# A change to a kernel

A Trainium2 kernel in raw Bass. Each change is traced through the code before it is run; then its result is given, and at the end why.

## The inputs

From the reference program:

~~~python
D_MODEL = 1024
BATCH = 1
SEQ = 256
DEPTH = 2
DEC_BATCH = 1
DEC_SEQ = 512
PAST_LEN = 128
GRID_W = 64
N_MIXERS = 2
EXPAND = 2
BRANCH_WIDTH = EXPAND * D_MODEL
SSD_HEAD_DIM = 64
SSD_HEADS = BRANCH_WIDTH // SSD_HEAD_DIM
SSD_GROUPS = 4
SSD_STATE = 128
SSD_CONV = 5
SSD_CHUNK = 128
SSD_CONV_DIM = BRANCH_WIDTH + 2 * SSD_GROUPS * SSD_STATE
NA_HEAD_DIM = 64
NA_HEADS = BRANCH_WIDTH // NA_HEAD_DIM
NA_KH = 8
NA_KW = 16
MEM_TOKENS = 256
MEM_HEADS = 4
MEM_HEAD_DIM = D_MODEL // MEM_HEADS
MEM_WIDTH = MEM_HEADS * MEM_HEAD_DIM
MIX_WIDTH = BRANCH_WIDTH + MEM_WIDTH
SSD_IN = MIX_WIDTH + SSD_CONV_DIM + 2 * SSD_HEADS + MEM_WIDTH
NA_IN = MIX_WIDTH + 3 * BRANCH_WIDTH + MEM_WIDTH
N_SSD_LAYERS = (DEPTH + 1) // 2
N_NA_LAYERS = DEPTH // 2
EPS = 1e-6
kernel_name = 'hybrid_ssd_natten_memory_encoder'
_drawn_inputs = setup_inputs
def setup_inputs(seed: int = 0) -> dict:
    key = jax.random.key(seed)
    ks = jax.random.split(key, 20)
    f32 = jnp.float32
    def nrm(k, shape, scale):
        return jax.random.normal(k, shape, f32) * scale
    def dt_bias(k):
        dt = jnp.exp(jax.random.uniform(k, (N_SSD_LAYERS, SSD_HEADS), f32,
                                        np.log(1e-3), np.log(1e-1)))
        return dt + jnp.log(-jnp.expm1(-dt))
    def a_log(k):
        return jnp.log(jax.random.uniform(k, (N_SSD_LAYERS, SSD_HEADS), f32, 1.0, 16.0))
    return {
        'x_prompt': nrm(ks[0], (BATCH, SEQ, D_MODEL), 1.0),
        'x_sample': nrm(ks[1], (DEC_BATCH, DEC_SEQ, D_MODEL), 1.0),
        'mem_prompt': nrm(ks[2], (BATCH, MEM_TOKENS, D_MODEL), 1.0),
        'mem_sample': nrm(ks[3], (DEC_BATCH, MEM_TOKENS, D_MODEL), 1.0),
        'pre_g': 1.0 + nrm(ks[4], (DEPTH, D_MODEL), 0.02),
        'post_g': 1.0 + nrm(ks[5], (DEPTH, D_MODEL), 0.02),
        'mem_g': 1.0 + nrm(ks[6], (DEPTH, D_MODEL), 0.02),
        'w_mem_kv': nrm(ks[7], (DEPTH, D_MODEL, 2 * MEM_WIDTH), D_MODEL ** -0.5),
        'w_out': nrm(ks[8], (DEPTH, MIX_WIDTH, D_MODEL), MIX_WIDTH ** -0.5),
        'ssd_w_in': nrm(ks[9], (N_SSD_LAYERS, D_MODEL, SSD_IN), D_MODEL ** -0.5),
        'ssd_conv_w': nrm(ks[10], (N_SSD_LAYERS, SSD_CONV, SSD_CONV_DIM), SSD_CONV ** -0.5),
        'ssd_conv_b': nrm(ks[11], (N_SSD_LAYERS, SSD_CONV_DIM), 0.02),
        'ssd_dt_bias_f': dt_bias(ks[12]),
        'ssd_dt_bias_b': dt_bias(ks[13]),
        'ssd_a_log_f': a_log(ks[14]),
        'ssd_a_log_b': a_log(ks[15]),
        'ssd_d': 1.0 + nrm(ks[16], (N_SSD_LAYERS, SSD_HEADS), 0.02),
        'ssd_norm_g': 1.0 + nrm(ks[17], (N_SSD_LAYERS, BRANCH_WIDTH), 0.02),
        'na_w_in': nrm(ks[18], (N_NA_LAYERS, D_MODEL, NA_IN), D_MODEL ** -0.5),
        'na_rpb': nrm(ks[19], (N_NA_LAYERS, NA_HEADS, 2 * NA_KH - 1, 2 * NA_KW - 1), 0.1),
    }
def setup_inputs(seed=0):
    import zlib
    import numpy as np
    out = dict(_drawn_inputs(seed))
    spreads = {}
    factors = {'mem_g': 8.0, 'ssd_d': 14.027, 'ssd_norm_g': 8.413, 'na_rpb': 22.668}
    for name, (base, spread) in spreads.items():
        noise = np.random.default_rng([zlib.crc32(name.encode()), seed]).standard_normal(out[name].shape)
        drawn = base * np.exp(spread * noise) if base else spread * noise
        out[name] = jnp.asarray(drawn.astype(out[name].dtype))
    for name, factor in factors.items():
        out[name] = (out[name] * factor).astype(out[name].dtype)
    return out
~~~

## The kernel

This version passes the check below. Parts that the changes do not touch are left out, as marked.

~~~python
from contextlib import ExitStack
import concourse.bass as bass
from concourse import mybir
P = 128
D = 1024
KC = D // P
NP_, NS = 256, 512
T = NP_ + NS
NT = T // P
MIX = 3072
INNER = 2048
CONV = 3072
HEADS = 32
# ... lines 14 to 20 left out
SPAN = [(0, NP_), (NP_, T)]
# ... lines 22 to 24 left out
    def __init__(self, start=0):
        self.base, self.k, self.start, self.per = 0, start, start, None
    def enter(self, i, per):
        self.at, self.per, self.base = self.k, per, i * per
    def leave(self, trips):
        assert self.k - self.at == self.per, (self.k - self.at, self.per)
        self.k, self.base = self.at + self.per * trips, 0
    def next(self):
        self.k += 1
# ... lines 34 to 36 left out
class Chain:
    def __init__(self, eng, sem, start=0):
        self.eng, self.sem, self.n = eng, sem, Count(start)
# ... lines 40 to 43 left out
    def wait(self, value=None):
        self.eng.wait_ge(self.sem, self.n.value if value is None else value)
    def link(self, ins):
        self.add(ins)
        self.wait()
def encoder_kernel(nc, x_prompt, x_sample, mem_prompt, mem_sample, pre_g, post_g, mem_g, w_mem_kv, w_out,
# ... lines 50 to 52 left out
    with ctx:
        ctx.enter_context(nc.allow_non_contiguous_dma(reason="small constants"))
        def sb(name, shape, dt=F32):
            return ctx.enter_context(nc.sbuf_tensor(name, shape, dt))
        def sem(name):
            return ctx.enter_context(nc.semaphore(name))
        Hh, Hl = sb("Hh", [P, KC, T], F32R), sb("Hl", [P, KC, T], F32R)
        Wraw = sb("Wraw", [P, 2, 1024])
        Wh, Wl = sb("Wh", [P, 2, 1024], F32R), sb("Wl", [P, 2, 1024], F32R)
        Mh, Ml = sb("Mh", [P, 2, T], F32R), sb("Ml", [P, 2, T], F32R)
        acc = sb("acc", [P, NT, D])
        ident, mask_u, mask_l, ones = (sb(n, [P, P]) for n in ("ident", "mask_u", "mask_l", "ones"))
# ... lines 65 to 83 stand in the diff
                kw = {names[i]: dims[i] for i in range(1, len(dims))}
                return v.rearrange(f"p ({' '.join(names)}) -> p {' '.join(names)}", **kw)
        def dram(name, shape):
            return nc.dram_tensor(name, shape, F32, kind="Internal").ap()
        x1_dram = dram("x1_dram", [T, D])
# ... lines 89 to 93 left out
        raw_landed = [sem("raw_landed0"), sem("raw_landed1")]
        w_ready, unit_done = sem("w_ready"), sem("unit_done")
        half_done, dense_free = sem("half_done"), sem("dense_free")
        out_done, out_added = sem("out_done"), sem("out_added")
        mix_ready = sem("mix_ready")
        passed = sem("passed")
        dve_c, act_c, pool_c = sem("dve_c"), sem("act_c"), sem("pool_c")
        U = {k: Count() for k in ("sp", "pool", "pe", "act", "dve")}
        HF, HD = ({k: Count() for k in ("pe", "act", "dve")} for _ in range(2))
        OF, OD = ({k: Count() for k in ("pe", "dve", "sp")} for _ in range(2))
        MX = {k: Count() for k in ("pe", "dve")}
        CH = {"dve": Count(), "act": Count(), "pool": Count()}
# ... lines 106 to 116 left out
        def load_f(sp, w, col):
            load_unit(sp, w.rearrange("(k p) c -> p k c", p=P)[:, :, col], KC)
        def load_out(sp, layer, rows):
            w = w_out[layer, rows, :].rearrange("(k p) c -> p k c", p=P)
            for h in range(2):
                load_unit(sp, w[:, :, h * 512:(h + 1) * 512], 2)
        def split_unit(pool):
            u, c = U["pool"], CH["pool"]
            s = u.k % 2
            pool.wait_ge(raw_landed[s], u.base * 8 + 16 * (u.k // 2 + 1))
            pool.wait_ge(unit_done, u.value + 1)
            settle(pool)
            pool.tensor_scalar(Wh[:, s, :], Wraw[:, s, :], 1.0, 1.0, ALU.mult, ALU.mult).then_inc(pool_c, 1)
            c.next()
            pool.wait_ge(pool_c, c.value)
            pool.tensor_tensor(Wl[:, s, :], Wraw[:, s, :], Wh[:, s, :].bitcast(F32), ALU.subtract)\
                .then_inc(w_ready, 1)
# ... lines 134 to 141 stand in the diff
            wl = Wl[:, s, :].rearrange("p (k c) -> p k c", k=KC)
# ... lines 143 to 149 stand in the diff
                if t1 == spans[-1][1]:
                    mm.then_inc(unit_done, units)
                else:
                    mm.then_inc(half_done, 1)
                    hd.next()
            for _ in range(units):
                u.next()
        def act_take(act, fns, units=1):
            u, h, hd = U["act"], HF["act"], HD["act"]
            for n, fn in enumerate(fns):
                if n < len(fns) - 1:
                    act.wait_ge(half_done, hd.value + 1)
                    hd.next()
                else:
                    for _ in range(units):
                        u.next()
                    act.wait_ge(unit_done, u.value + 2)
                fn(DB[h.k % 2]).then_inc(dense_free, 1)
                h.next()
        def take_spans(act, dst, func=ACT.Copy, scale=1.0):
            act_take(act, [lambda b: act.activation(dst[:, 0:NP_], b[:, 0:NP_], func, scale=scale),
                           lambda b: act.activation(dst[:, NP_:T], b[:, 0:NS], func, scale=scale)])
# ... lines 172 to 193 left out
        def dve_out(dve):
            u, o, od = U["dve"], OF["dve"], OD["dve"]
            for half in range(2):
                u.next()
                for i in range(NT):
                    dst = acc[:, i, half * 512:(half + 1) * 512]
                    if i < NT - 1:
                        od.next()
                        dve.wait_ge(out_done, od.value)
                    else:
                        dve.wait_ge(unit_done, u.value + 2)
                    dve.tensor_tensor(dst, A[4 + o.k % 2][:, :], dst, ALU.add).then_inc(out_added, 1)
                    o.next()
        def loop(eng, trips, counts):
            class L:
                def __enter__(s):
                    s.l = eng.Fori(0, trips)
                    i = s.l.__enter__()
                    for c, per in counts:
                        c.enter(i, per)
                    return i
                def __exit__(s, *a):
                    r = s.l.__exit__(*a)
                    if a[0] is None:
                        for c, _ in counts:
                            c.leave(trips)
                    return r
            return L()
        def setup():
            with nc.Block() as block:
                @block.gpsimd
                def _(pool):
# ... lines 226 to 232 left out
                    c.add(pool.affine_select(out=ident[:, :], in_=ident[:, :], compare_op=ALU.not_equal, fill=1.0,
                                             base=0, pattern=[[-1, P]], channel_multiplier=1))
                    c.add(pool.affine_select(out=mask_u[:, :], in_=mask_u[:, :], compare_op=ALU.is_ge, fill=0.0,
                                             base=0, pattern=[[1, P]], channel_multiplier=-1))
                    c.link(pool.affine_select(out=mask_l[:, :], in_=mask_l[:, :], compare_op=ALU.is_ge, fill=0.0,
                                              base=0, pattern=[[-1, P]], channel_multiplier=1))
                @block.tensor
                def _(pe):
                    pe.sem_inc(unit_done, 2)
                @block.scalar
                def _(act):
                    act.sem_inc(dense_free, 2)
                @block.vector
# ... lines 246 to 307 stand in the diff
            def __call__(self, H, k, i):
                return H[:, k, i * P:(i + 1) * P]
        class ByColumn:
            def rows(self, i):
                return 4 if i < 2 else 8
            def __call__(self, H, k, i):
# ... lines 314 to 341 stand in the diff
            where = InOrder() if L == 0 else ByColumn()
            def timed(x, q, out):
                if L == 0:
                    return x
# ... lines 346 to 380 stand in the diff
                        sp.dma_start(macc_dram.rearrange("(i p) c -> p i c", p=P), acc[:, :, :])\
                            .then_inc(stored, 16)
                        sp.wait_ge(stored, 16)
# ... lines 384 to 531 stand in the diff
            xtok = r(2, NT, P)
            xw = r(2, NT, P)
            bT, cT = r(T), r(T)
# ... lines 535 to 545 left out
            sd = btok[:, 0, 0:NT]
# ... lines 547 to 586 left out
            def evicted(dense):
                return half0 + 2 * (dense + 1) + 2
            def evicted_z(n):
                return evicted(dense_index(n) + (n < LAST) + group_unit(n))
            def out_unit(n):
                return unit0 + unit_index(n) + (n < LAST) + group_unit(n) + 1
            with nc.Block() as block:
# ... lines 594 to 957 left out
                def _(pe):
# ... lines 959 to 1003 left out
                    for n in range(PAIRS):
# ... lines 1005 to 1042 left out
                        if out_in(n):
                            pe_out(pe)
                    pe_out(pe)
                    pe.wait_ge(mix_ready, MX["pe"].value)
                    pe.wait_ge(sq_summed, PAIRS)
# ... lines 1048 to 1056 stand in the diff
            B = [(0, 0, 256, NP_ + 128, NP_ + 64, 0, 3), (0, 256, 256, NP_ + 256, NP_ + 192, 0, 4),
                 (1, 0, 192, NP_, NP_, 256, 2), (1, 192, 192, NP_ + 384, NP_ + 320, 448, 5),
                 (2, 0, 160, 0, 0, 640, 0), (2, 160, 160, 128, 96, 800, 1)]
            S_AT = [0, 256, 512, 704, 896, 1056]
            NSC, NM = 1216, 960
            PTS = [(0, 0, 128, 1), (0, 128, 128, 3), (1, 0, 128, 3), (1, 128, 128, 4),
# ... lines 1063 to 1067 left out
            PT = r(2, 12, P)
            nmx, nmax, sums, rinv = (r(NT, 2) for _ in range(4))
            (bm_ready, scored, max_ready, prob_ready, prob_normed, p_turned, pT_ready, pv_done,
             v_turned, v_taken, gated, hi_ready) = (
                sem("n_" + x) for x in (
# ... lines 1073 to 1083 left out
            with nc.Block() as block:
                @block.sync
                def _(sp):
                    def step(n, a, prev):
# ... lines 1088 to 1100 left out
                        if a == 0 and prev:
                            load_out(sp, 1, bass.ds(n * P - 256, 256))
                    steps(sp, [(U["sp"], 10)], step, lambda: load_out(sp, 1, slice(14 * P, 16 * P)))
                @block.gpsimd
# ... lines 1105 to 1110 stand in the diff
                                                  pattern=[[col, n], [0, rows]], channel_multiplier=part))
                    bound(0, 32, 8, 7, 8, -1)
# ... lines 1113 to 1121 left out
                    def biases(n, a, prev):
                        pool.wait_ge(bias_landed[a], (n - a) * 32 + 64)
                        if prev:
                            pool.wait_ge(max_ready, n * 2)
# ... lines 1126 to 1260 left out
                def _(pe):
# ... lines 1262 to 1266 left out
                    def score(n):
# ... lines 1268 to 1270 left out
                        for b, (bk, c0, w, q0, k0, _, _) in enumerate(B):
                            for h in range(2):
# ... lines 1273 to 1275 left out
                                if b == len(B) - 1:
                                    mm.then_inc(scored, 1)
                    def turn_p(n):
                        for h in range(2):
                            pe.wait_ge(prob_normed, n * 2 + (h + 1))
                            for j, (b, k0, w, _) in enumerate(PTS):
                                at = S_AT[b] + k0
                                mm = pe.transpose(A[3 * h + j // 4][0:w, (j % 4) * P:(j % 4 + 1) * P],
                                                  Sb[:, h, at:at + w], ident[:, :])
                            mm.then_inc(p_turned, 1)
                    def apply_v(n):
                        pe.wait_ge(pT_ready, n * 2 + 2)
                        for b, blk in enumerate(B):
                            o = blk[6]
# ... lines 1290 to 1299 stand in the diff
                        pe_dense(pe)
                        pe_dense(pe)
# ... lines 1302 to 1308 left out
                        if prev:
                            if a == 0:
                                pe_out(pe)
                            pe.wait_ge(gated, n)
                        score(n)
                    def end():
                        turn_p(15)
                        apply_v(15)
# ... lines 1317 to 1324 stand in the diff
            landed, res_landed, summed, squared, rooted, done, stored = (
                sem(n + x) for x in ("landed", "res_landed", "summed", "squared", "rooted", "done", "stored"))
            with nc.Block() as block:
                @block.sync
                def _(sp):
                    sp.dma_start(gain, post_g[L:L + 1, :].broadcast_to([P, D])).then_inc(landed, 16)
                    if L == 0:
                        sp.dma_start(macc, macc_dram.rearrange("(i p) c -> p i c", p=P)).then_inc(landed, 16)
# ... lines 1333 to 1347 left out
                def _(dve):
                    c = chain(dve, "dve")
                    if L == 0:
                        dve.wait_ge(landed, 32)
                        for i in range(NT):
                            dve.scalar_tensor_tensor(acc[:, i, :], acc[:, i, :], rssd[:, i:i + 1], macc[:, i, :],
                                                     ALU.mult, ALU.add).then_inc(summed, 1)
                    dve.wait_ge(landed, 16)
# ... lines 1356 to 1358 left out
                    for i in range(NT):
                        c.link(dve.scalar_tensor_tensor(acc[:, i, :], acc[:, i, :], rr[:, i:i + 1], gain,
                                                        ALU.mult, ALU.mult))
                        dve.tensor_tensor(acc[:, i, :], acc[:, i, :], res[:, i, :], ALU.add).then_inc(done, 1)
                @block.scalar
                def _(act):
                    for i in range(NT):
# ... lines 1366 to 1368 left out
                            act.wait_ge(squared, i)
                        act.activation(junk, acc[:, i, :], ACT.Square, accum_out=ss[:, i:i + 1]).then_inc(squared, 1)
# ... lines 1371 to 1382 stand in the diff
_OUTS = [(1, NP_, D), (1, NS, D)]
# ... lines 1384 to 1398 left out
~~~

## The check

Each version is built for the chip and then run in the instruction-level simulator with its race detector on. The run must end, and the outputs must be finite and agree with the reference within bounds. A version can fail by a data race, a semaphore race, a deadlock, NaN or inf, wrong values, a read of memory that it has not written, or a refusal by the build. The simulator fills memory that was never written with NaN and refuses most reads of bytes that still belong to an earlier tile.

## Change 1, to the kernel above

~~~diff
--- before.py
+++ after.py
@@ -65,19 +65,20 @@
         eps = sb("eps", [P, 1])
         rssd = sb("rssd", [P, NT])
         NR = 25032
-        R = sb("R", [P, NR])
+        phases = iter(range(9))
         bank = [ctx.enter_context(nc.psum_tensor(f"bank{i}", [P, 512], F32)) for i in range(8)]
         DB, A = bank[0:2], bank[2:8]
         class Region:
-            def __init__(self):
-                self.at = 0
+            def __init__(self, phase, size=NR):
+                self.at, self.size = 0, size
+                self.R = phase.enter_context(nc.sbuf_tensor(f"R{next(phases)}", [P, size], F32))
             def __call__(self, *dims):
                 n = 1
                 for d in dims:
                     n *= d
-                v = R[:, self.at:self.at + n]
+                v = self.R[:, self.at:self.at + n]
                 self.at += n
-                assert self.at <= NR, self.at
+                assert self.at <= self.size, self.at
                 if len(dims) == 1:
                     return v
                 names = "abcd"[:len(dims)]
@@ -134,8 +135,9 @@
             u.next()
         def settle(eng):
             eng.sem_inc(passed, 1)
-        def pe_dense(pe, spans=SPAN, units=1):
+        def pe_dense(pe, spans=SPAN, units=1, H=None):
             u, h, hd = U["pe"], HF["pe"], HD["pe"]
+            hh, hl = H or (Hh, Hl)
             s = u.k % 2
             pe.wait_ge(w_ready, u.value + 3)
             wh = Wh[:, s, :].rearrange("p (k c) -> p k c", k=KC)
@@ -143,7 +145,7 @@
             for t0, t1 in spans:
                 pe.wait_ge(dense_free, h.value + 1)
                 for k in range(KC):
-                    for i, (w, x) in enumerate(((wh, Hh), (wh, Hl), (wl, Hh))):
+                    for i, (w, x) in enumerate(((wh, hh), (wh, hl), (wl, hh))):
                         mm = pe.matmul(DB[h.k % 2][:, 0:t1 - t0], w[:, k, :], x[:, k, t0:t1],
                                        start=(k == 0 and i == 0), stop=(k == KC - 1 and i == 2))
                 h.next()
@@ -246,62 +248,60 @@
                 def _(dve):
                     dve.sem_inc(out_added, 2)
         class Norm:
-            def __init__(self, name, tiles, gain, where, xn, small, h_free):
-                self.tiles, self.gain, self.where, self.xn, self.h_free = tiles, gain, where, xn, h_free
+            def __init__(self, name, tiles, gain, where, xn, small, H=None):
+                self.tiles, self.gain, self.where, self.xn, self.H = tiles, gain, where, xn, H or (Hh, Hl)
                 self.ss, self.sd, self.r = small
                 self.sums, self.roots, self.normed, self.turned, self.hi, self.lo = (
                     sem(f"{name}_{x}") for x in ("sums", "roots", "normed", "turned", "hi", "lo"))
-            def act(self, act, ready=None, junk=None):
+            def act_sums(self, act, junk, ready=None, then=None):
                 n = len(self.tiles)
                 for i, x in enumerate(self.tiles):
                     if ready is not None:
-                        ready(act, i)
+                        ready(i)
                     if i:
                         act.wait_ge(self.sums, i)
                     act.activation(junk, x, ACT.Square, accum_out=self.ss[:, i:i + 1]).then_inc(self.sums, 1)
+                    if then is not None:
+                        then(i)
                 act.wait_ge(self.sums, n)
                 act.activation(self.sd[:, 0:n], self.ss[:, 0:n], ACT.Sqrt, scale=1.0 / D, bias=eps[:, 0:1])\
                     .then_inc(self.roots, 1)
-                self.h_free(act)
-                for i in range(n):
-                    for half in range(2):
-                        act.wait_ge(self.turned, 2 * i + half + 1)
-                        k = slice(4 * half, 4 * half + 4)
-                        act.activation(self.where(Hh, k, i), self.src(i, half), ACT.Copy).then_inc(self.hi, 1)
+            def act_turned(self, act, i):
+                for half in range(2):
+                    act.wait_ge(self.turned, 2 * i + half + 1)
+                    k = slice(4 * half, 4 * half + 4)
+                    act.activation(self.where(self.H[0], k, i), self.src(i, half), ACT.Copy).then_inc(self.hi, 1)
             def src(self, i, half):
                 b = A[(2 * i + half) % 4][:, :]
                 if self.where.rows is None or self.where.rows(i) is None:
                     return b.rearrange("p (k t) -> p k t", k=4)
                 return b.rearrange("p (k r c) -> p k r c", k=4, r=2)
-            def dve(self, dve, c):
+            def dve_roots(self, dve, c):
                 n = len(self.tiles)
                 dve.wait_ge(self.roots, 1)
                 c.link(dve.reciprocal(self.r[:, 0:n], self.sd[:, 0:n]))
-                def lo(i):
-                    for half in range(2):
-                        k = slice(4 * half, 4 * half + 4)
-                        dve.wait_ge(self.hi, 2 * i + half + 1)
-                        dve.tensor_tensor(self.where(Hl, k, i), self.src(i, half),
-                                          self.where(Hh, k, i).bitcast(F32), ALU.subtract).then_inc(self.lo, 1)
-                for i in range(n):
-                    if i >= 2:
-                        dve.wait_ge(self.turned, 2 * (i - 1))
-                    dve.scalar_tensor_tensor(self.xn[i % 2], self.tiles[i], self.r[:, i:i + 1], self.gain,
-                                             ALU.mult, ALU.mult).then_inc(self.normed, 1)
-                    if i >= 1:
-                        lo(i - 1)
-                lo(n - 1)
-            def pe(self, pe):
-                for i in range(len(self.tiles)):
-                    pe.wait_ge(self.normed, i + 1)
-                    for half in range(2):
-                        if 2 * i + half >= 4:
-                            pe.wait_ge(self.lo, 2 * i + half - 3)
-                        for k in range(4):
-                            kk = 4 * half + k
-                            mm = pe.transpose(A[(2 * i + half) % 4][:, k * P:(k + 1) * P],
-                                              self.xn[i % 2][:, kk * P:(kk + 1) * P], ident[:, :])
-                        mm.then_inc(self.turned, 1)
+            def dve_normed(self, dve, i):
+                if i >= 2:
+                    dve.wait_ge(self.turned, 2 * (i - 1))
+                dve.scalar_tensor_tensor(self.xn[i % 2], self.tiles[i], self.r[:, i:i + 1], self.gain,
+                                         ALU.mult, ALU.mult).then_inc(self.normed, 1)
+            def dve_low(self, dve, i):
+                for half in range(2):
+                    k = slice(4 * half, 4 * half + 4)
+                    dve.wait_ge(self.hi, 2 * i + half + 1)
+                    dve.tensor_tensor(self.where(self.H[1], k, i), self.src(i, half),
+                                      self.where(self.H[0], k, i).bitcast(F32), ALU.subtract).then_inc(self.lo, 1)
+            def pe(self, pe, i):
+                pe.wait_ge(self.normed, i + 1)
+                for half in range(2):
+                    if 2 * i + half >= 4:
+                        pe.wait_ge(self.lo, 2 * i + half - 3)
+                    for k in range(4):
+                        kk = 4 * half + k
+                        mm = pe.transpose(A[(2 * i + half) % 4][:, k * P:(k + 1) * P],
+                                          self.xn[i % 2][:, kk * P:(kk + 1) * P], ident[:, :])
+                    mm.then_inc(self.turned, 1)
+            def pe_end(self, pe):
                 pe.wait_ge(self.lo, 2 * len(self.tiles))
         class InOrder:
             rows = None
@@ -314,28 +314,30 @@
                 t0, t1 = SPAN[0] if i < 2 else SPAN[1]
                 r, i = (4, i) if i < 2 else (8, i - 2)
                 return H[:, k, t0:t1].rearrange("p k (c r) -> p k r c", r=r)[:, :, 2 * i:2 * i + 2, :]
-        def memory_phase(L):
+        def memory_phase(phase, L):
             w_in = (ssd_w_in if L == 0 else na_w_in)[0]
             q_col, z_col = (S_Q if L == 0 else N_QM), INNER
             wkv = w_mem_kv[L]
-            r = Region()
+            r = Region(phase, NR - 2 * KC * 512)
             kT, vtok = r(8, 512), r(4, D)
-            gm, gp = r(D), r(D)
             xn = [r(D), r(D)]
-            junk = xn[0]
+            gain = r(D)
             small = [r(10) for _ in range(3)]
+            nmax, psum_, pinv = r(NT), r(NT), r(NT)
             mem = r(4, D)
-            vF = [r(512), r(512)]
-            qm, zm = mem[:, 0:2, 0:T], mem[:, 2:4, 0:T]
-            prob, pT, vh = r(NT, 256), r(2, T), r(4, 256)
-            gated = r(2, T)
-            nmax, psum_, pinv = r(NT), r(NT), r(NT)
+            vF = [mem[:, 2, 0:512], mem[:, 3, 0:512]]
+            with ExitStack() as kv_only:
+                Mem_h, Mem_l = (kv_only.enter_context(nc.sbuf_tensor(f"Mem_{x}{L}", [P, KC, 512], F32R)) for x in "hl")
+            heads = ExitStack()
+            qm, zm, pT, gated = (heads.enter_context(nc.sbuf_tensor(f"{x}{L}", [P, 2, T], F32))[:, :, :]
+                                 for x in ("qm", "zm", "pT", "gated"))
+            prob = heads.enter_context(nc.sbuf_tensor(f"prob{L}", [P, NT, 256], F32))
             n = f"m{L}_"
-            in_landed = [sem(f"{n}landed{i}") for i in range(4)]
+            mem_landed = [sem(f"{n}mem_landed{i}") for i in range(2)]
+            x_landed = [sem(f"{n}x_landed{i}") for i in range(2)]
             gain_landed = sem(n + "gain_landed")
-            v_turned, v_ready, vh_ready, scored, max_ready, prob_ready, prob_normed = (
-                sem(n + x) for x in ("v_turned", "v_ready", "vh_ready", "scored", "max_ready", "prob_ready",
-                                     "prob_normed"))
+            v_turned, v_taken, scored, max_ready, prob_ready, prob_normed = (
+                sem(n + x) for x in ("v_turned", "v_taken", "scored", "max_ready", "prob_ready", "prob_normed"))
             p_turned, pT_ready, mixed, gate_ready, hi_ready = (
                 sem(n + x) for x in ("p_turned", "pT_ready", "mixed", "gate_ready", "hi_ready"))
             stored = sem(n + "stored")
@@ -346,35 +348,51 @@
                 pat = "(r c) -> {} c r" if out else "(c r) -> {} c r"
                 lead = "p f" if len(x.shape) == 3 else "p"
                 return x.rearrange(f"{lead} {pat.format(lead)}", r=(4, 8)[q])
-            kv_units = U["pe"].k + 16
-            def h_used_by_kv(eng):
-                eng.wait_ge(unit_done, kv_units + 2)
-            mem_norm = Norm(n + "nm", [mem[:, i, :] for i in range(4)], gm, InOrder(), xn, small,
-                            lambda eng: None)
-            x_norm = Norm(n + "nx", [acc[:, i, :] for i in range(NT)], gp, where, xn, small, h_used_by_kv)
-            x_norm.ss, x_norm.sd, x_norm.r = (s[:, 4:10] for s in small)
+            mem_norm = Norm(n + "nm", [mem[:, i, :] for i in range(4)], gain, InOrder(), xn, small,
+                            H=(Mem_h, Mem_l))
+            x_norm = Norm(n + "nx", [acc[:, i, :] for i in range(NT)], gain, where, xn,
+                          [s[:, 4:10] for s in small])
             group = [0, 0, 1, 1, 1, 1]
-            with nc.Block() as block:
+            unit0, half0, out0, mix0 = U["pe"].k, HF["pe"].k, OF["pe"].k, MX["pe"].k
+            TURN_X = 2
+            def q_half(h):
+                return 16 + (0 if h == 0 else 8 * h)
+            def z_half(h):
+                return 16 + 4 + 8 * h
+            def evicted(half):
+                return half0 + half + 2
+            def out_unit(h):
+                return unit0 + 16 + (18 if h == 3 else 10 + 6 * h if h < 2 else 20) + 2
+            with heads, nc.Block() as block:
                 @block.sync
                 def _(sp):
                     for i in range(2):
                         src = (mem_prompt if i == 0 else mem_sample)[0].rearrange("(i p) c -> p i c", p=P)
-                        sp.dma_start(mem[:, 2 * i:2 * i + 2, :], src).then_inc(in_landed[i], 16)
-                    sp.dma_start(gm, mem_g[L:L + 1, :].broadcast_to([P, D])).then_inc(gain_landed, 16)
+                        sp.dma_start(mem[:, 2 * i:2 * i + 2, :], src).then_inc(mem_landed[i], 16)
+                    sp.dma_start(gain, mem_g[L:L + 1, :].broadcast_to([P, D])).then_inc(gain_landed, 16)
                     if L == 0:
                         sp.dma_start(acc[:, 0:2, :], x_prompt[0].rearrange("(i p) c -> p i c", p=P))\
-                            .then_inc(in_landed[2], 16)
+                            .then_inc(x_landed[0], 16)
                         sp.dma_start(acc[:, 2:6, :], x_sample[0].rearrange("(i p) c -> p i c", p=P))\
-                            .then_inc(in_landed[3], 16)
-                    sp.dma_start(gp, pre_g[L:L + 1, :].broadcast_to([P, D])).then_inc(gain_landed, 16)
-                    with loop(sp, 8, [(U["sp"], 2)]) as i:
+                            .then_inc(x_landed[1], 16)
+                    for u in range(16):
+                        if u == 2:
+                            sp.wait_ge(mem_norm.normed, 4)
+                            sp.dma_start(gain, pre_g[L:L + 1, :].broadcast_to([P, D])).then_inc(gain_landed, 16)
+                        load_f(sp, wkv, slice(u * P, (u + 1) * P))
+                    def load_head(h, base):
                         for s in range(2):
-                            load_f(sp, wkv, bass.ds(i * 256 + s * P, P))
-                    with loop(sp, 4, [(U["sp"], 6)]) as i:
-                        for base in (q_col, z_col):
-                            for s in range(2):
-                                load_f(sp, w_in, bass.ds(i * 256 + (base + s * P), P))
-                        load_out(sp, L, bass.ds(i * 256 + INNER, 256))
+                            load_f(sp, w_in, slice(base + h * 256 + s * P, base + h * 256 + (s + 1) * P))
+                    load_head(0, q_col)
+                    for h in range(4):
+                        load_head(h, z_col)
+                        if h < 3:
+                            load_f(sp, w_in, slice(q_col + (h + 1) * 256, q_col + (h + 1) * 256 + P))
+                        if h:
+                            load_out(sp, L, slice(INNER + (h - 1) * 256, INNER + h * 256))
+                        if h < 3:
+                            load_f(sp, w_in, slice(q_col + (h + 1) * 256 + P, q_col + (h + 2) * 256))
+                    load_out(sp, L, slice(INNER + 768, INNER + 1024))
                     OF["sp"].k += 4 * 2 * NT
                     if L == 0:
                         sp.wait_ge(out_added, OF["sp"].value + 2)
@@ -384,148 +402,186 @@
                 @block.gpsimd
                 def _(pool):
                     chain(pool, "pool")
-                    with loop(pool, 20, [(U["pool"], 2), (CH["pool"], 2)]):
-                        for s in range(2):
-                            split_unit(pool)
+                    for _ in range(40):
+                        split_unit(pool)
                 @block.scalar
                 def _(act):
-                    mem_norm.act(act, lambda e, i: e.wait_ge(in_landed[i // 2], 16) if i % 2 == 0 else None, junk)
-                    with loop(act, 4, [(U["act"], 2), (HF["act"], 2)]) as i:
-                        for s in range(2):
-                            act_take(act, [lambda b: act.activation(
-                                kT[:, bass.ds(i * 2 + s, 1), :].rearrange("p a t -> p (a t)"), b[:, :], ACT.Copy)])
-                    with loop(act, 4, [(U["act"], 2), (HF["act"], 2)]) as i:
-                        for s in range(2):
-                            act.wait_ge(v_turned, i * 2 + (s + 1))
-                            act_take(act, [lambda b: act.activation(vF[s], b[:, :], ACT.Copy)])
-                    x_norm.act(act, (lambda e, i: e.wait_ge(in_landed[2 + i // 2 if i < 2 else 3], 16)
-                                     if i in (0, 2) else None) if L == 0 else None, junk)
-                    with loop(act, 4, [(U["act"], 6), (HF["act"], 8), (HD["act"], 4)]) as i:
-                        for s in range(2):
-                            take_spans(act, qm[:, s, :], scale=1.0 / 16)
+                    mem_norm.act_sums(act, xn[0], lambda i: act.wait_ge(mem_landed[i // 2], 16) if i % 2 == 0 else None)
+                    for i in range(4):
+                        mem_norm.act_turned(act, i)
+                    def take_k(u):
+                        act_take(act, [lambda b: act.activation(kT[:, u, :], b[:, :], ACT.Copy)])
+                    x_norm.act_sums(act, mem[:, 0, :], (lambda i: act.wait_ge(x_landed[i // 2], 16)
+                                                        if i in (0, 2) else None) if L == 0 else None,
+                                    lambda i: take_k(0) if i == 3 else None)
+                    take_k(1)
+                    for u in range(2, 8):
+                        take_k(u)
+                        x_norm.act_turned(act, u - TURN_X)
+                    for u in range(8):
+                        if u >= 2:
+                            act.wait_ge(v_turned, u - 1)
+                        act_take(act, [lambda b: act.activation(vF[u % 2], b[:, :], ACT.Copy)])
+                    def take_q(h, s):
+                        if h:
+                            act.wait_ge(scored, 3 * h)
+                        take_spans(act, qm[:, s, :], scale=1.0 / 16)
+                    for s in range(2):
+                        take_q(0, s)
+                    for h in range(4):
+                        if h:
+                            act.wait_ge(gate_ready, 3 * h)
+                            if h > 1:
+                                act.wait_ge(unit_done, out_unit(h - 2))
+                            act.activation(Mh[:, :, :], gated, ACT.Copy).then_inc(hi_ready, 1)
                         for s in range(2):
                             take_spans(act, zm[:, s, :], ACT.Silu)
                         for t in range(NT):
                             if t % 2 == 0:
-                                act.wait_ge(max_ready, i * 3 + (t // 2 + 1))
+                                act.wait_ge(max_ready, h * 3 + t // 2 + 1)
                             act.activation(prob[:, t, :], A[t // 2][:, (t % 2) * 256:(t % 2 + 1) * 256], ACT.Exp,
                                            bias=nmax[:, t:t + 1], accum_out=psum_[:, t:t + 1])\
                                 .then_inc(prob_ready, 1)
-                        act.wait_ge(p_turned, i * 3 + 1)
+                        if h < 3:
+                            take_q(h + 1, 0)
+                        if h:
+                            for _ in range(2):
+                                U["act"].next()
+                        act.wait_ge(p_turned, h * 3 + 1)
                         act.activation(pT[:, :, 0:NP_], A[3][:, :].rearrange("p (m t) -> p m t", m=2), ACT.Copy)\
                             .then_inc(pT_ready, 1)
                         for m in range(2):
-                            act.wait_ge(p_turned, i * 3 + (2 + m))
+                            act.wait_ge(p_turned, h * 3 + 2 + m)
                             act.activation(pT[:, m, NP_:T], A[4 + m][:, :], ACT.Copy).then_inc(pT_ready, 1)
-                        act.wait_ge(gate_ready, i * 3 + 3)
-                        act.activation(Mh[:, :, :], gated, ACT.Copy).then_inc(hi_ready, 1)
-                        for _ in range(2):
-                            U["act"].next()
+                        if h < 3:
+                            take_q(h + 1, 1)
+                    act.wait_ge(gate_ready, 12)
+                    act.wait_ge(unit_done, out_unit(2))
+                    act.activation(Mh[:, :, :], gated, ACT.Copy).then_inc(hi_ready, 1)
+                    for _ in range(2):
+                        U["act"].next()
                 @block.vector
                 def _(dve):
                     c = chain(dve, "dve")
-                    dve.sem_inc(v_ready, 2)
+                    dve.wait_ge(gain_landed, 16)
+                    mem_norm.dve_roots(dve, c)
+                    for i in range(4):
+                        mem_norm.dve_normed(dve, i)
+                        if i:
+                            mem_norm.dve_low(dve, i - 1)
+                    mem_norm.dve_low(dve, 3)
+                    x_norm.dve_roots(dve, c)
                     dve.wait_ge(gain_landed, 32)
-                    mem_norm.dve(dve, c)
-                    with loop(dve, 4, [(U["dve"], 0)]) as i:
-                        for s in range(2):
-                            dve.wait_ge(v_turned, i * 2 + (s + 3))
-                            dve.tensor_copy(vtok[:, :, bass.ds(i * 256 + s * P, P)],
-                                            A[s][:, :].rearrange("p (t f) -> p t f", t=4)).then_inc(v_ready, 1)
-                    for _ in range(16):
-                        U["dve"].next()
-                        HF["dve"].next()
-                    x_norm.dve(dve, c)
+                    for i in range(NT):
+                        x_norm.dve_normed(dve, i)
+                        if i:
+                            x_norm.dve_low(dve, i - 1)
+                    x_norm.dve_low(dve, NT - 1)
+                    for u in range(8):
+                        dve.wait_ge(v_turned, u + 1)
+                        dve.tensor_copy(vtok[:, :, u * P:(u + 1) * P],
+                                        A[4 + u % 2][:, :].rearrange("p (t f) -> p t f", t=4)).then_inc(v_taken, 1)
                     dve.wait_ge(x_norm.normed, NT)
                     c.link(dve.memset(acc[:, :, :], 0.0))
-                    with loop(dve, 4, [(U["dve"], 6), (OF["dve"], 12), (OD["dve"], 10), (CH["dve"], 1), (HF["dve"], 8)]) as i:
-                        dve.tensor_copy(vh, vtok[:, :, bass.ds(i * 256, 256)]).then_inc(vh_ready, 1)
+                    for h in range(4):
                         for b in range(3):
-                            dve.wait_ge(scored, i * 3 + (b + 1))
+                            dve.wait_ge(scored, h * 3 + b + 1)
                             dve.tensor_reduce(nmax[:, 2 * b:2 * b + 2],
                                               A[b][:, :].rearrange("p (t m) -> p t m", t=2),
                                               AXX, ALU.max, negate=True).then_inc(max_ready, 1)
-                        dve.wait_ge(prob_ready, i * NT + NT)
+                        dve.wait_ge(prob_ready, h * NT + NT)
                         c.link(dve.reciprocal(pinv, psum_))
                         for t in range(NT):
                             dve.tensor_scalar(prob[:, t, :], prob[:, t, :], pinv[:, t:t + 1], None, ALU.mult)\
                                 .then_inc(prob_normed, 1)
-                        for _ in range(8):
-                            HF["dve"].next()
-                        dve.wait_ge(dense_free, HF["dve"].value + 2)
-                        dve.wait_ge(mixed, i * 3 + 1)
+                        if h:
+                            U["dve"].k = out_unit(h - 1) - 4
+                            dve_out(dve)
+                        dve.wait_ge(dense_free, evicted(z_half(h) + 4))
+                        if h:
+                            dve.wait_ge(mix_ready, mix0 + h)
+                        dve.wait_ge(mixed, h * 3 + 1)
                         dve.tensor_tensor(timed(gated[:, :, 0:NP_], 0, True),
                                           timed(A[0][:, :].rearrange("p (f t) -> p f t", f=2), 0, False),
                                           timed(zm[:, :, 0:NP_], 0, False), ALU.mult).then_inc(gate_ready, 1)
                         for f in range(2):
-                            dve.wait_ge(mixed, i * 3 + (2 + f))
+                            dve.wait_ge(mixed, h * 3 + 2 + f)
                             dve.tensor_tensor(timed(gated[:, f, NP_:T], 1, True), timed(A[1 + f][:, :], 1, False),
                                               timed(zm[:, f, NP_:T], 1, False), ALU.mult).then_inc(gate_ready, 1)
-                        dve.wait_ge(hi_ready, i + 1)
+                        dve.wait_ge(hi_ready, h + 1)
                         dve.tensor_tensor(Ml[:, :, :], gated, Mh[:, :, :].bitcast(F32), ALU.subtract)\
                             .then_inc(mix_ready, 1)
-                        for _ in range(4):
-                            U["dve"].next()
-                        dve_out(dve)
+                    U["dve"].k = out_unit(3) - 4
+                    dve_out(dve)
+                    U["dve"].k, HF["dve"].k = unit0 + 40, half0 + 48
                 @block.tensor
                 def _(pe):
-                    mem_norm.pe(pe)
-                    pe.sem_inc(v_turned, 2)
+                    for i in range(4):
+                        mem_norm.pe(pe, i)
+                    mem_norm.pe_end(pe)
                     kv = [(0, 512)]
-                    with loop(pe, 4, [(U["pe"], 2), (HF["pe"], 2)]):
+                    for u in range(8):
+                        pe_dense(pe, kv, H=(Mem_h, Mem_l))
+                        if u >= TURN_X:
+                            x_norm.pe(pe, u - TURN_X)
+                    for u in range(8):
+                        pe_dense(pe, kv, H=(Mem_h, Mem_l))
+                        pe.wait_ge(dense_free, HF["pe"].value + 2)
+                        if u >= 2:
+                            pe.wait_ge(v_taken, u - 1)
+                        for t in range(4):
+                            mm = pe.transpose(A[4 + u % 2][:, t * P:(t + 1) * P], vF[u % 2][:, t * P:(t + 1) * P],
+                                              ident[:, :])
+                        mm.then_inc(v_turned, 1)
+                    x_norm.pe_end(pe)
+                    for s in range(2):
+                        pe_dense(pe)
+                    for h in range(4):
                         for s in range(2):
-                            pe_dense(pe, kv)
-                    with loop(pe, 4, [(U["pe"], 2), (HF["pe"], 2)]) as i:
-                        for s in range(2):
-                            pe_dense(pe, kv)
-                            pe.wait_ge(dense_free, HF["pe"].value + 2)
-                            pe.wait_ge(v_ready, i * 2 + (s + 1))
-                            for t in range(4):
-                                mm = pe.transpose(A[s][:, t * P:(t + 1) * P], vF[s][:, t * P:(t + 1) * P],
-                                                  ident[:, :])
-                            mm.then_inc(v_turned, 1)
-                    pe.wait_ge(v_ready, 10)
-                    x_norm.pe(pe)
-                    with loop(pe, 4, [(U["pe"], 6), (HF["pe"], 8), (HD["pe"], 4), (OF["pe"], 12), (OD["pe"], 10),
-                                      (MX["pe"], 1)]) as i:
-                        pe_dense(pe)
-                        pe_dense(pe)
-                        pe.wait_ge(dense_free, HF["pe"].value + 2)
+                            pe_dense(pe)
+                        pe.wait_ge(dense_free, evicted(z_half(h)))
+                        if h:
+                            pe.wait_ge(gate_ready, 3 * h)
                         for t in range(NT):
                             for k in range(2):
                                 mm = pe.matmul(A[t // 2][:, (t % 2) * 256:(t % 2 + 1) * 256],
                                                qm[:, k, t * P:(t + 1) * P],
-                                               kT[:, bass.ds(i * 2 + k, 1), group[t] * 256:(group[t] + 1) * 256]
-                                               .rearrange("p a t -> p (a t)"), start=(k == 0), stop=(k == 1))
+                                               kT[:, h * 2 + k, group[t] * 256:(group[t] + 1) * 256],
+                                               start=(k == 0), stop=(k == 1))
                             if t % 2:
                                 mm.then_inc(scored, 1)
-                        pe_dense(pe)
-                        pe_dense(pe)
+                        if h < 3:
+                            pe_dense(pe)
+                        if h:
+                            pe_out(pe)
                         pe.wait_ge(out_added, OF["pe"].value + 2)
                         for t in range(NT):
-                            pe.wait_ge(prob_normed, i * NT + (t + 1))
+                            pe.wait_ge(prob_normed, h * NT + t + 1)
                             for m in range(2):
                                 out = A[3][:, m * 256 + t * P:m * 256 + (t + 1) * P] if t < 2 else \
                                     A[4 + m][:, (t - 2) * P:(t - 1) * P]
                                 mm = pe.transpose(out, prob[:, t, m * P:(m + 1) * P], ident[:, :])
                                 if t == 1 and m == 1 or t == NT - 1:
                                     mm.then_inc(p_turned, 1)
-                        pe.wait_ge(vh_ready, i + 1)
-                        pe.wait_ge(pT_ready, i * 3 + 3)
+                        if h < 3:
+                            pe_dense(pe)
+                        pe.wait_ge(pT_ready, h * 3 + 3)
+                        pe.wait_ge(v_taken, 8)
+                        v = vtok[:, :, h * 256:(h + 1) * 256]
                         for f in range(2):
                             for m in range(2):
-                                mm = pe.matmul(A[0][:, f * 256:(f + 1) * 256], vh[:, m, f * P:(f + 1) * P],
+                                mm = pe.matmul(A[0][:, f * 256:(f + 1) * 256], v[:, m, f * P:(f + 1) * P],
                                                pT[:, m, 0:NP_], start=(m == 0), stop=(m == 1))
                         mm.then_inc(mixed, 1)
                         for f in range(2):
                             for m in range(2):
-                                mm = pe.matmul(A[1 + f][:, :], vh[:, 2 + m, f * P:(f + 1) * P],
+                                mm = pe.matmul(A[1 + f][:, :], v[:, 2 + m, f * P:(f + 1) * P],
                                                pT[:, m, NP_:T], start=(m == 0), stop=(m == 1))
                             mm.then_inc(mixed, 1)
-                        pe_out(pe)
-        def ssd_phase():
+                    pe_out(pe)
+        def ssd_phase(phase):
             w_in = ssd_w_in[0]
-            r = Region()
+            r = Region(phase)
             raw = r(2, T + 6)
             conv = r(2, T + 2)
             xs = r(2, T)
@@ -1048,9 +1104,9 @@
                     for i in range(NT):
                         mm = pe.matmul(A[0][:, i:i + 1], sqsum[:, i * P:(i + 1) * P], ones[:, 0:1], start=True, stop=True)
                     mm.then_inc(summed, 1)
-        def attention_phase():
+        def attention_phase(phase):
             w_in = na_w_in[0]
-            r = Region()
+            r = Region(phase)
             qF, kF, vF, z, y = (r(T) for _ in range(5))
             V_FROM = [NP_ + t for t in (0, 64, 128, 192, 320, 384)] + [0, 96, 128]
             vT = r(len(V_FROM), P)
@@ -1105,6 +1161,7 @@
                 def _(pool):
                     c = chain(pool, "pool")
                     c.link(pool.memset(mask, 0.0))
+                    c.link(pool.memset(PT[:, :, 8:12, :], 0.0))
                     def bound(c0, n, rows, base, col, part):
                         m = mask[:, c0:c0 + n * rows].rearrange("p (j r) -> p j r", r=rows)
                         c.link(pool.affine_select(out=m, in_=m, compare_op=ALU.is_ge, fill=NEG, base=base,
@@ -1290,10 +1347,10 @@
                             bk, c0 = (0, (o - 2) * P) if o >= 2 else (1, o * P)
                             js = [j for j in range(12) if PTS[j][0] == b]
                             for j in js:
-                                w, t = PTS[j][2:]
+                                t = PTS[j][3]
                                 for h in range(2):
                                     f = slice(64 * h, 64 * h + 64)
-                                    mm = pe.matmul(A[bk][f, c0:c0 + P], vT[0:w, t, f], PT[0:w, h, j, :],
+                                    mm = pe.matmul(A[bk][f, c0:c0 + P], vT[:, t, f], PT[:, h, j, :],
                                                    start=(j == js[0]), stop=(j == js[1]))
                         mm.then_inc(pv_done, 1)
                     def step(n, a, prev):
@@ -1317,8 +1374,8 @@
                         pe_out(pe)
                     steps(pe, [(U["pe"], 10), (HF["pe"], 16), (HD["pe"], 8), (OF["pe"], 12), (OD["pe"], 10),
                                (MX["pe"], 1)], step, end)
-        def post_phase(L):
-            r = Region()
+        def post_phase(phase, L):
+            r = Region(phase)
             macc, res, gain, junk = r(NT, D), r(NT, D), r(D), r(D)
             ss, sd, rr = r(NT), r(NT), r(NT)
             n = f"p{L}_"
@@ -1371,12 +1428,10 @@
                     act.wait_ge(squared, NT)
                     act.activation(sd, ss, ACT.Sqrt, scale=1.0 / D, bias=eps[:, 0:1]).then_inc(rooted, 1)
         setup()
-        memory_phase(0)
-        ssd_phase()
-        post_phase(0)
-        memory_phase(1)
-        attention_phase()
-        post_phase(1)
+        for run in (lambda phase: memory_phase(phase, 0), ssd_phase, lambda phase: post_phase(phase, 0),
+                    lambda phase: memory_phase(phase, 1), attention_phase, lambda phase: post_phase(phase, 1)):
+            with ExitStack() as phase:
+                run(phase)
 _INS = ["x_prompt", "x_sample", "mem_prompt", "mem_sample", "pre_g", "post_g", "mem_g", "w_mem_kv", "w_out",
         "ssd_w_in", "ssd_conv_w", "ssd_conv_b", "ssd_dt_bias_f", "ssd_dt_bias_b", "ssd_a_log_f", "ssd_a_log_b",
         "ssd_d", "ssd_norm_g", "na_w_in", "na_rpb"]
~~~

### Trace

**Step 1. The diff in order.**
- `Region` makes one `R{n}` tensor per phase, with a `size`.
- `pe_dense` takes an optional `H` pair.
- `Norm` is split into per-tile methods and writes `self.H`.
- `memory_phase`: smaller region, `Mem_h`/`Mem_l`, and `qm`, `zm`, `pT`, `gated`, `prob` in `heads`. `vF` and x_norm's junk tile lie in `mem`, there is one `gain`, and the semaphores `mem_landed`, `x_landed` and `v_taken` are new.
- `out_unit`, `evicted`, `z_half` replace counts kept by `loop`. All five engine programs are unrolled and reordered over units, `DB`, `A[0..5]`, `unit_done`, `dense_free`, `out_done`, `mix_ready`.
- `attention_phase`: memset of `PT[:, :, 8:12, :]`, and `apply_v` reads all 128 rows.
- `post_phase`, `ssd_phase` and the driver take an `ExitStack`.

**Step 2. Space.** The region has 25032 − 8192 = 16840 floats. It takes kT 4096, vtok 4096, xn 2048, gain 1024, small 30, the three NT rows 18 and mem 4096, which is 15408. `Mem_h` and `Mem_l` take 8 × 512 × 2 = 8192 floats, so the sum equals NR. `heads` takes 4 × 1536 + 1536 = 7680 floats, under 8192, and lies over the `Mem` bytes. It fits.

**Step 3. Can `qm` overwrite `Mem_h` while it is read?** The first `qm` write is `take_q(0, 0)`, which waits `half_done` of unit 16. PE issues unit 16 after kv unit 15, and the Trainium skill's TensorE page states that matmuls start and complete in program order. The DVE reads of `Mem_h` precede `pe_end`. The overlay is ordered.

**Step 4. Norms.** Is `gain` replaced too soon? SP does `sp.wait_ge(mem_norm.normed, 4)` first, and DVE waits `gain_landed` 32 before the x tiles. Is `mem[:, 0, :]` free as junk? Act has finished `mem_norm.act_turned(act, 3)`, which needs `turned` 8, hence all four `normed`. `vF` in `mem[:, 2..3]` follows the same way. x_norm uses `A[0..3]` and V uses `A[4 + u % 2]`, so the banks are apart. `x_norm.pe_end` precedes the scores in `A[0..2]`.

**Step 5. Unit order, SP against PE (relative to `unit0`).** SP: kv 0–15; q0 16, 17; z0 18, 19; q1 20, 21; z1 22, 23; q2 first 24; `load_out` for head 0 at 25, 26; q2 second 27; z2 28, 29; q3 first 30; out1 31, 32; q3 second 33; z3 34, 35; out2 36, 37; out3 38, 39. PE goes the same way: at h = 1 two `pe_dense`, scores, `pe_dense` (24), `pe_out` (25, 26), later `pe_dense` (27). Pool splits 40. The orders agree.

**Step 6. Halves.** kv gives 16 halves, q0 16–19, z0 20–23, q1 24–27, z1 28–31. `z_half(1)` = 28 fits. `evicted(28)` = `half0 + 30`, with the initial 2, means 28 halves freed. `evicted(z_half(h) + 4)` covers the z halves before the DVE reads `zm`. Correct.

**Step 7. The meaning of `unit_done`.** `setup` gives `pe.sem_inc(unit_done, 2)`. `act_take` steps `u` and then waits `u.value + 2`, so index k done means the value k + 3. In `dve_out` each half does `u.next()` and, for i = 5, `dve.wait_ge(unit_done, u.value + 2)`. So `U["dve"].k` must be the index of the first out unit on entry. The removed loop confirms this: it stepped four times for two q and two z units, then called `dve_out` on units 4 and 5, whose waits were 7 and 8.

**Step 8. Does `out_unit(h) - 4` give that index?**
`return unit0 + 16 + (18 if h == 3 else 10 + 6 * h if h < 2 else 20) + 2`
- h = 0: 28, less 4 is 24; the first out unit is 25.
- h = 1: 34, less 4 is 30; it is 31.
- h = 2: 38, less 4 is 34; it is 36.
- h = 3: 36, less 4 is 32; it is 38.

All four are too low, by 1, 1, 2 and 6.

**Step 9. What the low value does at h = 1.** `U["dve"].k = out_unit(h - 1) - 4` sets 24. Tiles 0 to 4 of half 0 wait `out_done`, which stays right. Tile 5 waits `unit_done` ≥ 25 + 2 = 27 (plus `unit0`). That value is reached when unit 24, the q2 dense unit, ends, which is before `pe_out` begins. The fifth `out_done` already implies it, so the wait holds back nothing.

The DVE then runs `dve.tensor_tensor(dst, A[4 + o.k % 2][:, :], dst, ALU.add)`. `o.k` is 5 past an even start, so the bank is `A[5]`. PE writes tile 5 into that bank, and its completion is signalled only by `unit_done` 28. Between that matmul and this read no semaphore stands. In half 1 the last tile waits 28, which is the first half's end, so it has the same gap.

The body of `pe_out` is left out. `dve_out`, and the removed counts `(OD["pe"], 10)` against `(OF["pe"], 12)`, show five `out_done` per half with the sixth tile under `unit_done`.

**Step 10. Could another wait order it?** The DVE's previous wait is `out_done` for tile 4. PE may start tile 5 once tile 3 is added, and that tells nothing of tile 5's end. The following DVE wait comes too late. The PSUM page of the Trainium skill says that a TensorE write and a VectorE read of one bank and quadrant at once raise a collision. The same gap returns at heads 1, 2 and 3. For the last head the waits are 35 and 36, long past.

**Step 11. The other users of `out_unit`.** Act waits `unit_done` for `out_unit(h - 2)` before writing `Mh`. At h = 2 it waits 28 where 29 is needed, yet `take_q(2, 1)` already waited unit 27, which follows out0 on PE. At the end it waits 38 where out2 needs 40, but `gate_ready` 12 needs `mixed` of head 3, issued on PE after out2. Those two are covered by other edges.

**Step 12. Deadlock and the attention hunk.** At h, act waits `gate_ready` 3h, from the previous head's mixing, and the `hi_ready`/`mix_ready` handshake precedes `pe_out`. No cycle shows, and the low waits only loosen things.

In attention, the memset covers pieces 8 to 11. The rest of `PTS` is left out, so where the short pieces lie is not printed. The memset is linked before the mask and bias work on Pool. No earlier failure is claimed here.

**Step 13. Weighing.** The first fault met is in `memory_phase(0)` at head 1: the DVE's read of `A[5]` for the last tile of each output half is unordered with the PE write, because `out_unit` is short. The missing edge does not depend on schedule, so a race detector should report it before any value is compared. Wrong values would come second. The forecast is a data race on PSUM.

Verdict before the run: it fails with a data race (chance of passing: 4 in 100).

### Result

The version failed with a data race.

~~~text
PsumBankConflict: PSUM bank conflict (core 0): DVE READ(bank7) and the earlier PE WRITE(bank7) both use PSUM bank 7, partitions 0-31, and nothing orders them: the earlier instruction is PE instruction #1008 and engine DVE is only synchronized with PE instructions through #1002.
Prior Instruction I-2117 :  PE Matmult out=[dt.float32@bank7_set:[[512, 128], [1, 512]]] in=[dt.float32r@Wl_set+1536:[[2048, 128], [1, 512]], dt.float32r@Mh_set+1408:[[1536, 128], [1, 128]]] start_tensor_calc=False stop_tensor_calc=True tile_size=(128, 128) tile_position=(0, 0)  update:S[unit_done]++1
Current Instruction I-846 : DVE TensorTensor wait:S[unit_done]>=27 out=[dt.float32@acc_set+5120:[[6144, 128], [1, 512]]] in=[dt.float32@bank7_set:[[512, 128], [1, 512]], dt.float32@acc_set+5120:[[6144, 128], [1, 512]]] op=AluOpType.add  update:S[out_added]++1
~~~

## Why change 1 failed

Another version passed the same check. Against the failing version:

~~~diff
--- before.py
+++ after.py
@@ -361,8 +361,10 @@
                 return 16 + 4 + 8 * h
             def evicted(half):
                 return half0 + half + 2
+            def out_at(h):
+                return unit0 + (25, 31, 36, 38)[h]
             def out_unit(h):
-                return unit0 + 16 + (18 if h == 3 else 10 + 6 * h if h < 2 else 20) + 2
+                return out_at(h) + 2 + 2
             with heads, nc.Block() as block:
                 @block.sync
                 def _(sp):
@@ -495,7 +497,7 @@
                             dve.tensor_scalar(prob[:, t, :], prob[:, t, :], pinv[:, t:t + 1], None, ALU.mult)\
                                 .then_inc(prob_normed, 1)
                         if h:
-                            U["dve"].k = out_unit(h - 1) - 4
+                            U["dve"].k = out_at(h - 1)
                             dve_out(dve)
                         dve.wait_ge(dense_free, evicted(z_half(h) + 4))
                         if h:
@@ -511,7 +513,7 @@
                         dve.wait_ge(hi_ready, h + 1)
                         dve.tensor_tensor(Ml[:, :, :], gated, Mh[:, :, :].bitcast(F32), ALU.subtract)\
                             .then_inc(mix_ready, 1)
-                    U["dve"].k = out_unit(3) - 4
+                    U["dve"].k = out_at(3)
                     dve_out(dve)
                     U["dve"].k, HF["dve"].k = unit0 + 40, half0 + 48
                 @block.tensor
~~~

The rule, from the code: `dve_out` does `u.next()` and then waits `u.value + 2`. So `U["dve"].k` must enter as the index of the first out unit.

SP and PE put head 0's out units at 25 and 26. The diff sets `out_unit(h - 1) - 4`, which is 16 + 10 + 2 − 4 = 24. Tile 5 therefore waits `unit_done` ≥ 24 + 1 + 2 = 27, which unit 24 already gives. Unit 25's end gives 28. The DVE then reads `A[5]` (bank7) into `acc` tile 5, while its latest synchronisation reaches only PE #1002. The unordered write is PE #1008, the matmul that increments `unit_done`.

In the passing kernel the `loop` counts and four `U["dve"].next()` for two q and two z units made the waits exact.

`out_at` gives 25, 31, 36 and 38, and both assignments use it. Tile 5 now waits 28 and 29 at head 0, so the edge is restored: a cure. `out_unit` becomes `out_at(h) + 2 + 2`, the done value of the second out unit.

A chip could be harmed too. The PSUM page says TensorE writes and VectorE reads overlapping in one bank and quadrant raise `PSUM_COLLISION` and mostly return wrong data; even without overlap, nothing makes the sum final. Not run on a chip.

The trace in hindsight. Steps 8 and 9 decided it: entry index 24 against out unit 25, and a wait of 27 where 28 is needed, on `A[5]`. The message shows the same wait, bank and tile.

Steps 9 and 10 leaned on the body of `pe_out`, which is left out. The reported pair, a matmul into bank7 updating `unit_done`, confirms that the sixth tile signals there.

Step 11's low act waits (28 for 29, 38 for 40) were judged covered by other edges. It did not name head 3's, 34 for 35, which the wait on unit 33 in `take_q(3, 1)` covers. The passing version corrects all three. The repair leaves the overlay, the norms and the attention memset as they were, and that version passed.

To carry over. When unrolled, reordered units replace a running count with a closed formula, list each unit's index in load order and check the formula at every head against the exact semaphore value the last, separately signalled tile needs.
